# A change to a kernel

A Trainium2 kernel in raw Bass. Each change is traced through the code before it is run; then its result is given, and at the end why.

## The inputs

From the reference program:

~~~python
D_MODEL = 1024
BATCH = 1
SEQ = 256
DEPTH = 1
BRANCH_WIDTH = 512
N_BRANCH = 4
GDN_HEADS = 4
GDN_DK = 128
GDN_DV = 128
GDN_CONV = 4
GDN_CHUNK = 64
GDN_QK = GDN_HEADS * GDN_DK
GDN_V = GDN_HEADS * GDN_DV
CONF_WIDTH = BRANCH_WIDTH
CONF_KERNEL = 31
GMLP_WIDTH = BRANCH_WIDTH
GMLP_GROUPS = 4
GMLP_CHUNK = 128
SC_WIDTH = BRANCH_WIDTH
SC_KERNEL = 3
MOE_GROUPS = 8
MOE_PER_GROUP = 8
N_EXPERTS = MOE_GROUPS * MOE_PER_GROUP
MOE_TOPK = 2
D_EXPERT = 512
MOE_BLOCK = 256
EPS = 1e-6
SPLIT_SIZES = (GDN_QK, GDN_QK, GDN_V, GDN_V, GDN_HEADS, GDN_HEADS,
               2 * CONF_WIDTH, 2 * GMLP_WIDTH, 3 * SC_WIDTH, N_BRANCH * D_MODEL)
SPLIT_POINTS = tuple(int(p) for p in np.cumsum(SPLIT_SIZES)[:-1])
D_IN = int(sum(SPLIT_SIZES))
kernel_name = 'hybrid_gated_parallel_mixers_hier_moe'
~~~

The reference program's inputs, by name, type and shape:

~~~text
x: float32 [1, 256, 1024]
mix_norm_w: float32 [1, 1024]
w_in: float32 [1, 1024, 9736]
gdn_conv_w: float32 [1, 4, 1536]
gdn_A_log: float32 [1, 4]
gdn_dt_bias: float32 [1, 4]
gdn_norm_w: float32 [1, 128]
conf_conv_w: float32 [1, 31, 512]
conf_conv_b: float32 [1, 512]
conf_ln_w: float32 [1, 512]
conf_ln_b: float32 [1, 512]
gmlp_ln_w: float32 [1, 512]
gmlp_ln_b: float32 [1, 512]
gmlp_w_s: float32 [1, 4, 128, 128]
gmlp_b_s: float32 [1, 4, 128]
sc_conv_w: float32 [1, 3, 512]
w_branch: float32 [1, 4, 512, 1024]
w_out: float32 [1, 1024, 1024]
moe_norm_w: float32 [1, 1024]
router_grp: float32 [1, 1024, 8]
router_exp: float32 [1, 1024, 64]
w_gate: float32 [1, 64, 1024, 512]
w_up: float32 [1, 64, 1024, 512]
w_down: float32 [1, 64, 512, 1024]
final_norm_w: float32 [1024]
~~~

## The kernel

This version passes the check below. Parts that the changes do not touch are left out, as marked.

~~~python
import concourse.bass as bass
from concourse import mybir
from contextlib import ExitStack
def hybrid_trunk_kernel(nc, x, mix_norm_w, w_in, gdn_conv_w, gdn_A_log, gdn_dt_bias, gdn_norm_w,
                        conf_conv_w, conf_conv_b, conf_ln_w, conf_ln_b, gmlp_ln_w, gmlp_ln_b,
                        gmlp_w_s, gmlp_b_s, sc_conv_w, w_branch, w_out, moe_norm_w, router_grp,
                        router_exp, w_gate, w_up, w_down, final_norm_w, out):
    f32 = mybir.dt.float32
    f32r = mybir.dt.float32r
    u32 = mybir.dt.uint32
    ALU = mybir.AluOpType
    ACT = mybir.ActivationFunctionType
    AXX = mybir.AxisListType.X
    P = 128
    _, SEQ, D = x.shape
    NT = SEQ // P
    KC = D // P
    BW = w_branch.shape[2]
    NCH = BW // P
    H = gdn_A_log.shape[1]
    CH = 64
    TAPS = gdn_conv_w.shape[1]
    CTAPS = conf_conv_w.shape[1]
    STAPS = sc_conv_w.shape[1]
    NG = router_grp.shape[2]
    NE = router_exp.shape[2]
    EG = NE // NG
    FE = w_gate.shape[3]
    FC = FE // P
    EPS = 1e-6
    EB = 4
    SL = P // EB
    NB = NE // EB
    HK = KC // 2
    PB = 2 * HK + FC
    R = 6
    PIECE = KC * BW
    OQ, OK, OV, OZ = 0, BW, 2 * BW, 3 * BW
    OAB = 4 * BW
    OCA = OAB + 2 * H
    OCG = OCA + BW
    OGU, OGV = OCG + BW, OCG + 2 * BW
    OSB, OSC, OSX = OGV + BW, OGV + 2 * BW, OGV + 3 * BW
    OG = OSX + BW
    def gate_cols(i, half):
        return ("in", OG + i * D + half * BW)
    FRONT = [("in", OK), ("in", OQ), ("in", OV), ("in", OCA), ("in", OCG),
# ... lines 48 to 53 left out
    NF = len(FRONT)
    TOKEN_MAJOR = (PGV, PO0, PO1)
    EMPTIED_BY_ACT = (PK, PQ, PV, PCA, PCG, PSC, PG3A, PG3B, PG2A, PG2B, PG1A, PG1B, PG0A, PG0B)
    UNITS = [(m, h) for m in range(NF) for h in range(4 if FRONT[m][0] == "branch" else 2)]
    UNIT = {unit: u for u, unit in enumerate(UNITS)}
    NJ = 2 * NF
    NHI = 3
    LO_BY_DVE = (0, 1, 2)
    FRONT_SLOTS = (0, 1, 2, 4)
    def front_slot(m):
        return FRONT_SLOTS[(m - (NF - 4)) % 4]
    def front_full(m):
        return f"ring_full{front_slot(m)}", 16 * sum(1 for i in range(m + 1) if front_slot(i) == front_slot(m))
    FRONT_FULL = [16 * sum(1 for i in range(NF) if front_slot(i) == s) for s in range(R)]
    def job_used(j):
        m, h = divmod(j, 2)
        if m in TOKEN_MAJOR and h == 0:
            return "halves_used", TOKEN_MAJOR.index(m) + 1
        mine = [UNIT[unit] for unit in UNITS if unit[0] == m]
        return "proj_done", (mine[-1] if m in TOKEN_MAJOR else mine[(h + 1) * len(mine) // 2 - 1]) + 1
    def jobs_by(unit):
        m, h = unit
        units = 4 if FRONT[m][0] == "branch" else 2
        return 2 * m + (1 + h if m in TOKEN_MAJOR else (h + 1) * 2 // units)
    def lo_made(j):
        dve = j in LO_BY_DVE
        return ("lo_dve" if dve else "lo_pool"), sum(1 for i in range(j + 1) if (i in LO_BY_DVE) == dve)
    def units_through(m):
        return sum(1 for unit in UNITS if unit[0] <= m)
    def bank_free(u):
        act = UNITS[u][0] in EMPTIED_BY_ACT
        count = sum(1 for v in range(u + 1) if (UNITS[v][0] in EMPTIED_BY_ACT) == act)
        return ("proj_taken_act" if act else "proj_taken_dve"), count
    ctx = ExitStack()
    with ctx:
        def sb(name, shape, dt=f32):
            return ctx.enter_context(nc.sbuf_tensor(name, shape, dt))
        ONCE = {
# ... lines 92 to 98 left out
        class Signals(dict):
            def __missing__(self, name):
                for counter, events in ONCE.items():
                    if name in events:
                        self[name] = self[counter]
                        return self[name]
                self[name] = ctx.enter_context(nc.semaphore(name))
                return self[name]
            def at(self, name, n):
                for events in ONCE.values():
                    if name in events:
                        return self[name], events.index(name) + 1
                return self[name], n
        S = Signals()
        BLK = KC * P + 16
        NBLK = 20
        with (nc.sbuf_tensor("ring_parts", [P, R, PIECE], f32r) as ring_parts,
              nc.sbuf_tensor("arena_parts", [P, NBLK, BLK], f32r) as arena_parts):
# ... lines 117 to 119 left out
        conf_pad = sb("conf_pad", [P, NCH, CTAPS - 1 + SEQ])
        def hi_buffer(j):
            o = (j % NHI) * (PIECE // 2)
            return ring_parts[:, 5, o:o + PIECE // 2] if o < PIECE else ring_parts[:, 3, 0:PIECE // 2]
        def chunks(m):
            return NCH if FRONT[m][0] == "branch" else KC
        def hi_part(j):
            m = j // 2
            k = chunks(m) // 2 if m in TOKEN_MAJOR else chunks(m)
            return hi_buffer(j).rearrange("p (k n) -> p k n", k=k)
        def lo_part(j, of=ring_parts):
            m, h = divmod(j, 2)
            w = of[:, front_slot(m), :].rearrange("p (k n) -> p k n", k=chunks(m))
            if m in TOKEN_MAJOR:
                return w[:, h * chunks(m) // 2:(h + 1) * chunks(m) // 2, :]
            n = PIECE // chunks(m) // 2
            return w[:, :, h * n:(h + 1) * n]
        def weights(j):
            return lo_part(j, ring)
        def plain(a):
            return a.bitcast(f32)
        def blk(n, width=NCH * SEQ):
            return arena[:, n, 0:width]
        def cht(n):
            return blk(n).rearrange("p (c t) -> p c t", c=NCH)
        def tht(n):
            return blk(n).rearrange("p (t h d) -> p t h d", t=NT, h=H)
        def thf(n):
            return blk(n).rearrange("p (a d) -> p a d", d=P)
        def padded(n, pad):
            return blk(n, NCH * (pad + SEQ)).rearrange("p (c t) -> p c t", c=NCH)
        k_in, q_in, v_in = padded(0, TAPS - 1), padded(2, TAPS - 1), padded(4, TAPS - 1)
        k_ch, q_ch, v_ch = cht(1), cht(3), cht(5)
        k_tok, q_tok, vb_tok = tht(0), tht(2), tht(4)
        kbg_tok, qd_tok = tht(1), tht(3)
# ... lines 155 to 157 left out
        Q_ = tht(12)
        A_, U_ = tht(13), tht(13)
        AT = tht(8)
        T_, V_ = tht(2), tht(3)
        u_tok = tht(5)
        wT = tht(7)
# ... lines 164 to 175 left out
        def blk_lo(n):
            return arena_parts[:, n, 0:NCH * SEQ].rearrange("p (c t) -> p c t", c=NCH)
        BRANCH_LO = (blk_lo(14), blk_lo(6), blk_lo(15), blk_lo(14))
# ... lines 179 to 195 left out
        NM = 6
# ... lines 197 to 205 left out
        NPRM = 3 * TAPS + CTAPS + STAPS + 3
        RQ, RK, RV = 0, TAPS, 2 * TAPS
        RC = 3 * TAPS
        RS = RC + CTAPS
        RCB = RS + STAPS
        RLW, RLB = RCB + 1, RCB + 2
# ... lines 212 to 214 left out
        def sm(n):
            a = cursor[0]
            cursor[0] += n
            return small[:, a:a + n]
# ... lines 219 to 241 left out
        def th(a):
            return a.rearrange("p (t h) -> p t h", t=NT)
        bank = [ctx.enter_context(nc.psum_tensor(f"bank{i}", [P, 512], f32)) for i in range(8)]
        def bank4(b):
            return bank[b][:, :].rearrange("p (h d) -> p h d", h=4)
        X0, X1, Y0, Y1 = 4, 5, 6, 7
        x2 = arena[:, 2:4, 0:D]
        xm = arena[:, 4:6, 0:D]
        xmT = arena[:, 7:9, 0:D].rearrange("p a (k t) -> p a k t", k=HK)
        xgT = blk(6).rearrange("p (k s) -> p k s", k=KC)
        gate_t = blk(7)[:, 0:FE]
        hid = blk(7)[:, FE:2 * FE]
        hidT = blk(8)[:, 0:FE].rearrange("p (j s) -> p j s", j=FC)
        y_sb = blk(9)
        moe_w = arena[:, 13, 0:D]
        fin_w = arena[:, 11, 0:D]
        w_rt = blk(12)[:, 0:KC * (NG + NE)].rearrange("p (k e) -> p k e", k=KC)
        tabs = blk(10)[:, 0:4 * NT * NE].rearrange("p (n t e) -> p n t e", n=4, t=NT)
        assigned, weight, slot, tmp64 = tabs[:, 0], tabs[:, 1], tabs[:, 2], tabs[:, 3]
        onehot = blk(14)[:, 0:NT * P].rearrange("p (t e s) -> p t e s", t=NT, e=EB)
        onehot_w = blk(14)[:, NT * P:2 * NT * P].rearrange("p (t e s) -> p t e s", t=NT, e=EB)
        scatter = blk(15)[:, 0:NT * P]
        lg = blk(15)[:, 512:512 + NT * (NG + NE)].rearrange("p (t e) -> p t e", t=NT)
        zeros = conf_pad[:, 0, 0:P]
        upper_strict = sb("upper_strict", [P, P])
        iota_s = sb("iota_s", [P, SL])
        npass_f = sb("npass_f", [P, 8])
        npass_i = sb("npass_i", [P, 2], mybir.dt.int32)
        acc = [[bank[2 * t + n] for n in range(2)] for t in range(NT)]
        y_out = arena[:, 16:18, 0:D]
        r8 = conf_pad[:, 1, 0:16 * NT * 8].rearrange("p (n t e) -> p n t e", t=NT, e=8)
        best_index = sb("best_index", [P, 2, NT, 8], u32)
        grp_exp = sb("grp_exp", [P, NT, NG])
        block = ctx.enter_context(nc.Block())
        @block.sync
        def _(sp):
            for t in range(NT):
                sp.dma_start(x_sb[:, t, :], x[0, t * P:(t + 1) * P, :]).then_inc(S[f"x_loaded{t}"], 16)
            for m, (kind, c) in enumerate(FRONT):
                slot_m = ring[:, front_slot(m), :]
                if m >= 4:
                    sp.wait_ge(*S.at("proj_done", units_through(m - 4)))
                if kind == "in":
                    src = w_in[0, :, c:c + BW].rearrange("(p k) n -> p k n", k=KC)
                    dst = slot_m.rearrange("p (k n) -> p k n", k=KC)
                elif kind == "branch":
                    src = w_branch[0, c].rearrange("(k p) n -> p k n", p=P)
                    dst = slot_m.rearrange("p (k n) -> p k n", k=NCH)
                else:
                    src = w_out[0, :, c:c + BW].rearrange("(k p) n -> p k n", p=P)
                    dst = slot_m.rearrange("p (k n) -> p k n", k=KC)
                sp.dma_start(dst, src).then_inc(S[f"ring_full{front_slot(m)}"], 16)
                if m == 0:
                    for n, o in ((RQ, 0), (RK, BW), (RV, 2 * BW)):
                        sp.dma_start(prm_rows[n:n + TAPS, :], gdn_conv_w[0, :, o:o + BW]).then_inc(S["prm_loaded"], 16)
                    sp.dma_start(prm_rows[RC:RC + CTAPS, :], conf_conv_w[0]).then_inc(S["prm_loaded"], 16)
                    sp.dma_start(prm_rows[RS:RS + STAPS, :], sc_conv_w[0]).then_inc(S["prm_loaded"], 16)
                    for n, v in ((RCB, conf_conv_b), (RLW, conf_ln_w), (RLB, conf_ln_b)):
                        sp.dma_start(prm_rows[n:n + 1, :], v).then_inc(S["prm_loaded"], 16)
                    sp.dma_start(ws_sb, gmlp_w_s[0].rearrange("g i j -> i g j")).then_inc(S["ws_loaded"], 16)
            FREED_BY = (NF - 4, NF - 3, NF - 2, NF - 2, NF - 1, NF - 1)
            def batch(it, b, first=False):
                for j in range(PB):
                    dst = ring[:, j % R, :]
                    if j < 2 * HK:
                        w = w_up if j % 2 else w_gate
                        kp = j // 2
                        src = w[0, bass.ds(b * EB, EB)].rearrange(
                            "e (p k) n -> p e k n", k=KC)[:, :, 2 * kp:2 * kp + 2, :]
                        dst = dst.rearrange("p (e k n) -> p e k n", e=EB, k=2)
                    else:
                        src = w_down[0, bass.ds(b * EB, EB)].rearrange(
                            "e (p j) n -> p e j n", j=FC)[:, :, j - 2 * HK, :]
                        dst = dst.rearrange("p (e n) -> p e n", e=EB)
                    if first and j < R:
                        sp.wait_ge(*S.at("proj_done", units_through(FREED_BY[j])))
                    else:
                        sp.wait_ge(*S.at("ring_free", it * PB + (j - R + 1)))
                    sp.dma_start(dst, src).then_inc(S[f"ring_full{j % R}"], 16)
            batch(0, 0, first=True)
            with sp.Fori(1, NB) as b:
                batch(b, b)
            sp.wait_ge(*S.at("npass_ready", 1))
            n = sp.value_load(npass_i[0:1, 0:1], min_val=1, max_val=SEQ // SL)
            with sp.If(n > 1):
                with sp.Fori(1, n) as ps:
                    with sp.Fori(0, NB) as b:
                        batch(ps * NB + b, b)
        @block.gpsimd
        def _(pool):
            made = [0]
            def put(ins):
                made[0] += 1
                ins.then_inc(S["pool_chain"], 1)
                pool.wait_ge(*S.at("pool_chain", made[0]))
            def keep(t, pattern, base, cm, op=ALU.is_ge, fill=0.0):
                put(nc.gpsimd.affine_select(out=t, in_=t, compare_op=op, fill=fill, base=base,
                                            pattern=pattern, channel_multiplier=cm))
            NCK = P // CH
            def in_chunk(t):
                v = t.rearrange("p (b c) -> p b c", c=CH)
                keep(v, [[-CH, NCK], [0, CH]], 0, 1)
                keep(v, [[CH, NCK], [0, CH]], CH - 1, -1)
            put(nc.gpsimd.memset(ident[:, :], 0.0))
            keep(ident[:, :], [[-1, P]], 0, 1, ALU.not_equal, 1.0)
            nc.gpsimd.memset(ones[:, :], 1.0).then_inc(S["ident_ready"], 1)
            nc.gpsimd.memset(mhalf, -0.5)
            put(nc.gpsimd.memset(same_chunk[:, :], 1.0))
# ... lines 350 to 352 left out
            for t in (k_in, q_in, v_in):
                nc.gpsimd.memset(t[:, :, 0:TAPS - 1], 0.0)
            put(nc.gpsimd.memset(conf_pad[:, :, 0:CTAPS - 1], 0.0))
            for t, sign, strict in ((up_incl, 1, 0), (lo_incl, -1, 0), (lo_strict, -1, 1)):
                put(nc.gpsimd.tensor_copy(t[:, :], same_chunk[:, :]))
# ... lines 358 to 360 left out
            put(nc.gpsimd.memset(merge_lo[:, :], 0.0))
            for n in range(NM):
                s = 1 << n
                v = merge[:, n, :].rearrange("p (b h c) -> p b h c", h=2, c=s)[:, :, 1, :]
# ... lines 365 to 371 left out
            put(nc.gpsimd.iota(iota_s[:, :], pattern=[[1, SL]], base=0, channel_multiplier=0,
                               allow_small_or_imprecise_dtypes=True))
            pool.sem_inc(S["masks_ready"], 1)
            def split_lo(first, last):
                for j in range(2 * first, 2 * last + 2):
                    if j not in LO_BY_DVE:
                        pool.wait_ge(*S.at("hi_ready", j))
                        nc.gpsimd.tensor_tensor(lo_part(j), weights(j), plain(hi_part(j)),
                                                ALU.subtract).then_inc(S["lo_pool"], 1)
            pool.wait_ge(*S.at("ws_taken", 1))
            nc.gpsimd.affine_select(out=wcT[:, :, :], in_=wcT[:, :, :], compare_op=ALU.is_ge, fill=0.0, base=0,
                                    pattern=[[0, H], [1, P]], channel_multiplier=-1).then_inc(S["wc_ready"], 1)
            def power(ready, done, dst, src):
                pool.wait_ge(*S.at(ready, 1))
                nc.gpsimd.tensor_tensor(dst, src, mhalf[:, 0:src.shape[-1]], ALU.pow).then_inc(S[done], 1)
            split_lo(PQ, PV)
            power("ssk_ready", "rk_ready", rk, ssk)
# ... lines 389 to 403 left out
        def _(pe):
# ... lines 405 to 457 left out
            def tr(dst, src, n=P):
                return nc.tensor.transpose(dst, src, ident[0:n, 0:n])
# ... lines 460 to 466 left out
            def parameters():
                pe.wait_ge(*S.at("prm_loaded", 16 * 8))
                for c in range(NCH):
                    last = tr(bank[X0][:, c * 52:c * 52 + NPRM], prm_rows[:, c * P:(c + 1) * P], NPRM)
                last.then_inc(S["prm_done"], 1)
                pe.wait_ge(*S.at("ws_loaded", 16))
                for g in range(H):
                    last = tr(bank4(X1)[:, g, :], ws_sb[:, g, :])
                last.then_inc(S["ws_done"], 1)
            def beta_and_g():
                pe.wait_ge(*S.at("wab_split", 2))
                for t in range(NT):
                    ab_t = bank[Y0][:, t * 2 * H:(t + 1) * 2 * H]
                    for k in range(KC):
                        x_h, x_l = (v[:, k, t * P:(t + 1) * P] for v in (xnT_hi, xnT_lo))
                        w_h, w_l = w_abs_hi[:, k, :], w_abs_lo[:, k, :]
                        mm(ab_t, x_h, w_h, start=k == 0, stop=False)
                        mm(ab_t, x_h, w_l, start=False, stop=False)
                        last = mm(ab_t, x_l, w_h, start=False, stop=k == KC - 1)
                last.then_inc(S["ab_done"], 1)
            def decays():
                pe.wait_ge(*S.at("g_ready", 1))
                pe.wait_ge(*S.at("pads_ready", 1))
                for t in range(NT):
                    g_t = th(gl)[:, t, :]
                    mm(bank[Y1][:, t * 2 * H:t * 2 * H + H], up_incl[:, :], g_t, start=True, stop=True)
                    last = mm(bank[Y1][:, t * 2 * H + H:(t + 1) * 2 * H], same_chunk[:, :], g_t,
                              start=True, stop=True)
                last.then_inc(S["gc_done"], 1)
                pe.wait_ge(*S.at("prm_taken", 1))
                pe.wait_ge(*S.at("ws_taken", 1))
                for t in range(NT):
                    for h in range(H):
                        last = mm(bank4(X0 + t)[:, h, :], g_wide[:, t, h, :], up_incl[:, :], start=True, stop=True)
                last.then_inc(S["rows_done"], 1)
            COUNTS = {"kn_ready": NT, "qn_ready": NT, "vb_ready": NT, "decay_taken": NT, "KK_taken": NT * H}
            def transposes(ready, taken, done, dst0, src):
                pe.wait_ge(*S.at(ready, COUNTS.get(ready, 1)))
                for name in taken:
                    pe.wait_ge(*S.at(name, COUNTS.get(name, 1)))
                for t in range(NT):
                    for h in range(H):
                        last = tr(bank4(dst0 + t)[:, h, :], src(t, h))
                last.then_inc(S[done], 1)
            def products(waits, done, dst0, lhsT, rhs):
                for name, n in waits:
                    pe.wait_ge(*S.at(name, n))
                for t in range(NT):
                    for h in range(H):
                        last = mm(bank4(dst0 + t)[:, h, :], lhsT[:, t, h, :], rhs[:, t, h, :], start=True, stop=True)
                last.then_inc(S[done], 1)
            def merge_u(n):
                products([("QM_ready", n), ("T_ready", n), ("LT_taken" if n == 1 else "W_taken", 1 if n == 1 else n - 1)],
                         "U_done", Y0, QM, T_)
            def merge_w(n):
                waits = [("U_taken", n), ("AT_taken" if n == 1 else "W_taken", 1 if n == 1 else n - 1)]
                if n < NM - 1:
                    products(waits, "TU_done", X0, V_, U_)
                products(waits, "TUt_done", Y0, U_, V_)
            def solve():
                products([("vb_ready", NT), ("W_taken", NM - 1)], "u_done", X0, V_, vb_tok)
                products([("kbg_ready", 1)], "wT_done", Y0, kbg_tok, V_)
            def chunk_v(c):
                t, b = divmod(c, P // CH)
                r = slice(b * CH, (b + 1) * CH)
                pe.wait_ge(*S.at("wT_taken", 1))
                pe.wait_ge(*S.at("u_taken", 1))
                pe.wait_ge(*S.at("state_ready", c))
                pe.wait_ge(*S.at("mix_taken", NCH))
                for h in range(H):
                    last = mm(bank4(X0 + t)[r, h, :], wT[:, t, h, r], state[:, h, :], start=True, stop=True)
                last.then_inc(S["ws_state"], 1)
            def chunk_o(c):
                t, b = divmod(c, P // CH)
                r = slice(b * CH, (b + 1) * CH)
                pe.wait_ge(*S.at("vn_ready", c + 1))
                pe.wait_ge(*S.at("wT_taken", 1))
                pe.wait_ge(*S.at("kd_ready", 1))
                if c:
                    pe.wait_ge(*S.at("o_taken", c))
                    pe.wait_ge(*S.at("state_ready", c))
                for h in range(H):
                    if c:
                        mm(bank4(Y0)[r, h, :], qdT[:, t, h, r], state[:, h, :], start=True, stop=False)
                    last = mm(bank4(Y0)[r, h, :], AT[r, t, h, r], vn_tok[r, t, h, :], start=c == 0, stop=True)
                last.then_inc(S["o_done"], 1)
                if c < 3:
                    for h in range(H):
                        last = mm(bank4(Y1)[:, h, :], k_tok[r, t, h, :], vn_tok[r, t, h, :], start=True, stop=True)
                    last.then_inc(S["state_add"], 1)
            def mixed():
                pe.wait_ge(*S.at("gm_ln", 1))
                pe.wait_ge(*S.at("wc_ready", 1))
                pe.wait_ge(*S.at("u_taken", 1))
                for g in range(H):
                    for t in range(NT):
                        o = (g % 2) * SEQ + t * P
                        last = mm(bank[X0 + g // 2][:, o:o + P], gm_v[:, t, g * P:(g + 1) * P], wcT[:, g, :],
                                  start=True, stop=True)
                last.then_inc(S["mix_done"], 1)
            def conf_fwd():
                pe.wait_ge(*S.at("cf_conv", NCH))
                pe.wait_ge(*S.at("o_taken", 4))
                pe.wait_ge(*S.at("state_ready", 3))
                for t in range(NT):
                    for c in range(NCH):
                        last = tr(bank4(Y0 + t)[:, c, :], conf_acc[:, c, t * P:(t + 1) * P])
                last.then_inc(S["cfT_done"], 1)
            def conf_back():
                pe.wait_ge(*S.at("cf_norm", NT))
                for c in range(NCH):
                    for t in range(NT):
                        last = tr(bank[Y0 + c // 2][:, (c % 2) * SEQ + t * P:(c % 2) * SEQ + (t + 1) * P],
                                  cf_tok[:, t, c, :])
                last.then_inc(S["cfB_done"], 1)
            def o_back():
                pe.wait_ge(*S.at("on_ready", 1))
                for h in range(H):
                    for t in range(NT):
                        last = tr(bank[X0 + h // 2][:, (h % 2) * SEQ + t * P:(h % 2) * SEQ + (t + 1) * P],
                                  o_tok[:, t, h, :])
                last.then_inc(S["oT_done"], 1)
# ... lines 589 to 658 left out
            with pe.Fori(0, n) as ps:
                with pe.Fori(0, NB) as b:
                    it = ps * NB + b
                    pe.wait_ge(*S.at("onehot_ready", it + 1))
                    pe.wait_ge(*S.at("y_taken_act", it + 1))
                    pe.wait_ge(*S.at("y_taken_dve", it + 1))
                    for k in range(KC):
                        for t in range(NT):
                            last = mm(bank4(Y0 + k // HK)[:, k % HK, :], xm[:, t, k * P:(k + 1) * P],
                                      onehot[:, t].rearrange("p e s -> p (e s)"), start=t == 0, stop=t == NT - 1)
                        if k % HK == HK - 1:
# ... lines 670 to 676 left out
                    for j in range(2 * HK):
                        w = ring[:, j % R, :].rearrange("p (e k n) -> p e k n", e=EB, k=2)
                        dst = bank[X1] if j % 2 else bank[X0]
                        if j == 0:
                            pe.wait_ge(*S.at("xg_taken_act", it + 1))
                            pe.wait_ge(*S.at("xg_taken_dve", it + 1))
                        pe.wait_ge(*S.at(f"ring_full{j % R}", it * (16 * PB // R) + FRONT_FULL[j % R] + 16 * (j // R + 1)))
                        for kk in range(2):
                            k = 2 * (j // 2) + kk
                            for e in range(EB):
                                rows = slice(e * SL, (e + 1) * SL)
                                last = mm(dst[rows, :], xgT[:, k, rows], w[:, e, kk, :],
                                          start=k == 0, stop=k == KC - 1)
                        last.then_inc(S["ring_free"], 1)
                    pe.wait_ge(*S.at("hid_ready", it + 1))
                    for j in range(FC):
                        last = tr(bank4(X0)[:, j, :], hid[:, j::FC])
                    last.then_inc(S["hidT_done"], 1)
                    pe.wait_ge(*S.at("hidT_taken", it + 2))
                    for j in range(FC):
                        m = 2 * HK + j
                        w = ring[:, m % R, :].rearrange("p (e n) -> p e n", e=EB)
                        pe.wait_ge(*S.at(f"ring_full{m % R}", it * (16 * PB // R) + FRONT_FULL[m % R] + 16 * (m // R + 1)))
                        for n2 in range(2):
                            for e in range(EB):
                                rows = slice(e * SL, (e + 1) * SL)
                                last = mm(bank[Y0 + n2][rows, :], hidT[:, j, rows],
                                          w[:, e, n2 * BW:(n2 + 1) * BW], start=j == 0, stop=j == FC - 1)
                        last.then_inc(S["ring_free"], 1)
                    pe.wait_ge(*S.at("y_taken_act", it + 2))
                    pe.wait_ge(*S.at("y_taken_dve", it + 2))
                    for t in range(NT):
                        for n2 in range(2):
                            last = mm(acc[t][n2][:, :], scatter[:, t * P:(t + 1) * P],
                                      y_sb[:, n2 * BW:(n2 + 1) * BW], start=False, stop=False)
                    last.then_inc(S["summed"], 1)
            for t in range(NT):
                for n2 in range(2):
                    last = mm(acc[t][n2][:, :], zeros, y_sb[:, n2 * BW:(n2 + 1) * BW],
                              start=False, stop=True)
            last.then_inc(S["sum_closed"], 1)
        @block.vector
        def _(dve):
            V = nc.vector
            made = [0]
            def do(ins):
                made[0] += 1
                ins.then_inc(S["dve_chain"], 1)
                return made[0]
            def need(n):
                dve.wait_ge(*S.at("dve_chain", n))
            def link(ins):
                need(do(ins))
            def tell(ins, name):
                ins.then_inc(S[name], 1)
            def wait(name, n=1):
                dve.wait_ge(*S.at(name, n))
            def wide(v, n):
                return v.unsqueeze(2).to_broadcast([P, v.shape[1], n])
            def rows(m, n):
                return m.unsqueeze(1).to_broadcast([P, n, m.shape[-1]])
            def conv(src, dst, row, taps, name=None, chunks=range(NCH), first=0, last=None):
                last = taps if last is None else last
                at = {}
                for j in range(first, last):
                    for c in chunks:
# ... lines 743 to 748 left out
                        else:
                            ins = V.scalar_tensor_tensor(dst[:, c, :], x_j, w_j, dst[:, c, :], ALU.mult, ALU.add)
                        if name and j == last - 1 and c == chunks[-1]:
                            tell(ins, name)
                            wait(name)
# ... lines 754 to 756 left out
            def split_lo(j):
                if j:
                    wait("hi_ready", j)
                name, _ = lo_made(j)
                tell(V.tensor_tensor(lo_part(j), weights(j), plain(hi_part(j)), ALU.subtract), name)
            def split_y(n, y, m_before):
                if m_before is not None:
                    wait("proj_done", UNIT[m_before, 3] + 1)
                tell(V.tensor_copy(src_hi[:, :, :], y), "y_hi")
                wait("y_hi", n)
                tell(V.tensor_tensor(BRANCH_LO[4 - n if n < 4 else 0], y, plain(src_hi[:, :, :]), ALU.subtract), "y_split")
# ... lines 768 to 810 left out
            def silu(ch, t2, name):
                wait(name + "_tanh")
                tell(V.scalar_tensor_tensor(ch, t2, 1.0, ch, ALU.add, ALU.mult), name + "_act")
# ... lines 814 to 830 left out
            def norm(name, ssx):
                wait(f"sq{name}_done")
                link(V.tensor_reduce(ssx, squares, AXX, ALU.add))
                tell(V.tensor_scalar(ssx, ssx, 0.25, EPS, ALU.mult, ALU.add), f"ss{name}_ready")
# ... lines 835 to 842 left out
            tell(V.tensor_tensor(thf(1), thf(0), wide(bgk, P), ALU.mult), "kbg_ready")
# ... lines 844 to 856 left out
                tell(V.tensor_tensor(vb_tok[:, t], bank4(X0 + t), wide(th(e1)[:, t, :], P), ALU.mult), "vb_ready")
# ... lines 858 to 866 left out
            def conf_part():
                if conf_parts:
                    c0, j = conf_parts.pop(0)
                    conv(conf_pad, conf_acc, RC, CTAPS, None, range(c0, c0 + 2), j, min(j + 4, CTAPS))
# ... lines 871 to 886 left out
            for h in range(2):
# ... lines 888 to 890 left out
                tell(V.tensor_tensor(cx[:, 2 * h:2 * h + 2, STAPS - 1:], workA[:, 2 * h:2 * h + 2, :],
                                     bank[u % 4][:, :].rearrange("p (c t) -> p c t", c=2), ALU.mult), "proj_taken_dve")
            wait("LT_taken")
            wait("qdT_ready")
            link(V.tensor_tensor(thf(3), thf(12), rows(merge[:, 0, :], NT * H), ALU.mult))
            link(V.scalar_tensor_tensor(thf(3), thf(3), -1.0, rows(ident[:, :], NT * H), ALU.mult, ALU.add))
            link(V.tensor_tensor(thf(2), thf(11), rows(merge_lo[:, :], NT * H), ALU.mult))
            tell(V.scalar_tensor_tensor(thf(2), thf(2), -1.0, rows(ident[:, :], NT * H), ALU.mult, ALU.add), "T_ready")
            def merge_mask(n):
                wait("T_ready", 1)
                if n > 1:
                    wait("U_done", n - 1)
                tell(V.tensor_tensor(thf(11), thf(12), rows(merge[:, n, :], NT * H), ALU.mult), "QM_ready")
            def merge_take(n):
                if n < NM - 1:
                    wait("TU_done", n)
                wait("TUt_done", n)
                for t in range(NT):
                    if n < NM - 1:
                        last = V.tensor_tensor(T_[:, t], T_[:, t], bank4(X0 + t), ALU.subtract)
                        tell(last, "T_ready") if t else do(last)
                for t in range(NT):
                    last = V.tensor_tensor(V_[:, t], V_[:, t], bank4(Y0 + t), ALU.subtract)
                    tell(last, "W_taken") if t else do(last)
            def sc_out(h):
                u = UNIT[PSB, h]
                wait("proj_done", u + 1)
                w = workA[:, 2 * h:2 * h + 2, :]
                tell(V.tensor_tensor(w, w, bank[u % 4][:, :].rearrange("p (c t) -> p c t", c=2), ALU.mult),
                     "proj_taken_dve")
# ... lines 921 to 934 left out
            GATES = {PW3: PG3A, PW2: PG2A, PW1: PG1A, PW0: PG0A}
# ... lines 936 to 959 left out
            GC = 0.7978845608028654
            def gelu_unit(n, m, h, dst):
                u = UNIT[m, h]
                ps = bank[u % 4][:, :]
                s = blk(16 + n // 2)[:, (n % 2) * 512:(n % 2 + 1) * 512]
                wait("gelu_sq", n + 1)
                link(V.tensor_scalar(s, s, 0.044715, 1.0, ALU.mult, ALU.add))
                tell(V.tensor_tensor(s, s, ps, ALU.mult), "gelu_in")
                wait("gelu_tanh", n + 1)
                tell(V.scalar_tensor_tensor(dst, s, 1.0, ps, ALU.add, ALU.mult), "proj_taken_dve")
            def layer_stats(src, t):
                link(V.bn_stats(bnst[:, 6 * t:6 * t + 6], src))
                link(V.bn_aggr(mv[:, 2 * t:2 * t + 2], bnst[:, 6 * t:6 * t + 6]))
# ... lines 973 to 990 left out
            def chunk_new(c):
                t, b = divmod(c, P // CH)
                r = slice(b * CH, (b + 1) * CH)
                if c == 0:
                    wait("u_taken")
                    tell(V.tensor_copy(vn_tok[r, t], u_tok[r, t]), "vn_ready")
                else:
                    wait("ws_state", c)
                    tell(V.tensor_tensor(vn_tok[r, t], u_tok[r, t], bank4(X0 + t)[r], ALU.subtract), "vn_ready")
            def chunk_state(c):
                wait("state_add", c + 1)
                if c == 0:
                    tell(V.tensor_copy(state[:, :, :], bank4(Y1)), "state_ready")
                else:
                    wait("ws_state", c)
                    wait("o_done", c + 1)
                    link(V.tensor_tensor(state[:, :, :], state[:, :, :],
                                         wide(egl.rearrange("p (t h b) -> p t h b", t=NT, h=H)[:, c // 2, :, c % 2], P),
                                         ALU.mult))
                    tell(V.tensor_tensor(state[:, :, :], state[:, :, :], bank4(Y1), ALU.add), "state_ready")
            wait("U_done", NM - 1)
            chunk_new(0)
            conf_part()
# ... lines 1014 to 1070 left out
            for n in range(2):
                last = V.scalar_tensor_tensor(workA[:, 2 * n:2 * n + 2, :].rearrange("p c t -> p (c t)"), bank[X0 + n][:, :],
                                              w_gn, zbuf[:, 2 * n:2 * n + 2, :].rearrange("p c t -> p (c t)"),
                                              ALU.mult, ALU.mult)
                tell(last, "y0_ready") if n else do(last)
            for q in range(4):
                branch_unit(PW1, q)
# ... lines 1078 to 1086 left out
                tell(V.tensor_tensor(merged_lo[:, q // 2, 2 * (q % 2):2 * (q % 2) + 2, :], part, plain(hi),
                                     ALU.subtract), "merged_split")
            wait("xres_loaded", 32)
            for n, m in enumerate((PO0, PO1)):
                for t in range(NT):
                    u = UNIT[m, t]
                    wait("proj_done", u + 1)
                    o = x2[:, t, n * BW:(n + 1) * BW]
                    tell(V.scalar_tensor_tensor(o, bank[u % 4][:, :], 0.5, o, ALU.mult, ALU.add), "proj_taken_dve")
            link(V.memset(zeros, 0.0))
            for t in range(NT):
                wait("sq2_done", t + 1)
                tell(V.tensor_scalar(ss[:, t:t + 1], ss[:, t:t + 1], 1.0 / D, EPS, ALU.mult, ALU.add), "ss2_ready")
            wait("moew_loaded", 16)
            for t in range(NT):
                wait("rs2_ready", t + 1)
                tell(V.scalar_tensor_tensor(xm[:, t, :].rearrange("p (k q) -> p q k", k=KC),
                                            x2[:, t, :].rearrange("p (q k) -> p q k", k=KC), rs[:, t:t + 1],
                                            moe_w.rearrange("p (q k) -> p q k", k=KC), ALU.mult, ALU.mult), "xm_ready")
# ... lines 1106 to 1111 left out
            def by_group(v):
                return v.unsqueeze(2).to_broadcast([P, NT, NG, EG])
            def along(v, n=8):
                return v.to_broadcast([P, NT, n])
# ... lines 1116 to 1118 left out
            for t in range(NT):
                do(V.max(grp_max[:, t], lg[:, t, 0:NG]))
            need(made[0])
            for t in range(NT):
                do(V.max_index(best_index[:, 0, t], grp_max[:, t], lg[:, t, 0:NG]))
            tell(V.tensor_scalar(share[:, :, 0:1], grp_max[:, :, 0:1], -1.0, None, ALU.mult), "ngmax_ready")
            need(made[0])
# ... lines 1126 to 1131 left out
            for t in range(NT):
                do(V.max(exp_max[:, t], sel[:, t]))
            need(made[0])
            tell(V.tensor_tensor(share[:, :, 2:3], exp_max[:, :, 1:2], exp_max[:, :, 0:1], ALU.subtract), "gap_ready")
# ... lines 1136 to 1164 left out
            dve.sem_inc(S["y_taken_dve"], 1)
            n = dve.value_load(npass_i[0:1, 0:1], min_val=1, max_val=SEQ // SL)
            with dve.Fori(0, n) as ps:
                with dve.Fori(0, NB) as b:
# ... lines 1169 to 1185 left out
                    wait("gated", it + 1)
                    wait("ring_free", it * PB + 2 * HK)
                    V.scalar_tensor_tensor(hid, gate_t, 0.5, bank[X1][:, :], ALU.mult, ALU.mult).then_inc(S["hid_ready"], 1)
                    wait("ring_free", it * PB + PB)
                    V.tensor_copy(y_sb[:, BW:2 * BW], bank[Y1][:, :]).then_inc(S["y_taken_dve"], 1)
                V.tensor_scalar(slot, slot, float(-SL), None, ALU.add).then_inc(S["slots_moved"], 1)
                wait("slots_moved", ps + 1)
# ... lines 1193 to 1197 left out
            for t in range(NT):
                for n2 in range(2):
                    V.scalar_tensor_tensor(y_out[:, t, n2 * BW:(n2 + 1) * BW], acc[t][n2][:, :], rs[:, t:t + 1],
                                           fin_w[:, n2 * BW:(n2 + 1) * BW], ALU.mult, ALU.mult).then_inc(S["out_ready"], 1)
        @block.scalar
        def _(act):
            A = nc.scalar.activation
            def load(dst, src, name):
                act.dma_start(dst, src).then_inc(S[name], 16)
            def wait(name, n=1):
                act.wait_ge(*S.at(name, n))
            def tell(ins, name):
                ins.then_inc(S[name], 1)
# ... lines 1211 to 1228 left out
            def split_hi(unit=None):
                while jobs and (jobs[0] < NHI or unit and jobs[0] - NHI < jobs_by(unit)):
                    j = jobs.pop(0)
                    wait(*front_full(j // 2))
                    if j >= NHI:
                        wait(*job_used(j - NHI))
                    tell(A(hi_part(j), weights(j), ACT.Copy), "hi_ready")
# ... lines 1236 to 1243 left out
            def copy_unit(m, h, dst):
                u = UNIT[m, h]
                wait("proj_done", u + 1)
                tell(A(dst, bank[u % 4][:, :].rearrange("p (c t) -> p c t", c=2), ACT.Copy), "proj_taken_act")
                split_hi((m, h))
# ... lines 1249 to 1286 left out
            copy_unit(PCA, 0, conf_acc[:, 0:2, :])
            def take(done, dst0, dst, src, name):
                wait(*done)
                for t in range(NT):
                    ins = A(dst[:, t], bank4(src + t), ACT.Copy)
                    if t:
                        tell(ins, name)
# ... lines 1294 to 1312 left out
            def gate_unit(bi, g, h):
                m = (PG3A, PG2A, PG1A, PG0A)[bi] + g
                if bi > 1:
                    wait("gate_used", 4 * (bi - 2) + 2 * g + h + 1)
                u = UNIT[m, h]
                wait("proj_done", u + 1)
                A(tan[g][:, 2 * h:2 * h + 2, :], bank[u % 4][:, :].rearrange("p (c t) -> p c t", c=2), ACT.Tanh,
                  scale=0.5).then_inc(S["proj_taken_act"], 1)
                split_hi((m, h))
            def take_u(n):
                take(("U_done", n), 0, U_, Y0, "U_taken")
            take_u(1)
            split_hi((PSB, 1))
# ... lines 1326 to 1335 left out
            def gelu_act(n, m, h):
                u = UNIT[m, h]
                s = blk(16 + n // 2)[:, (n % 2) * 512:(n % 2 + 1) * 512]
                wait("proj_done", u + 1)
                if n == 0:
                    wait("proj_taken_dve", bank_free(UNIT[PW3, 3])[1])
                tell(A(s, bank[u % 4][:, :], ACT.Square), "gelu_sq")
                wait("gelu_in", n + 1)
                tell(A(s, s, ACT.Tanh, scale=0.7978845608028654), "gelu_tanh")
                split_hi((m, h))
            gelu_act(0, PGV, 0)
            take_u(5)
            gelu_act(1, PGV, 1)
            wait("TUt_done", NM - 1)
            load(bs_row, gmlp_b_s[0].rearrange("g i -> (g i)").rearrange("(a n) -> a n", a=1).to_broadcast([P, BW]), "bs_loaded")
            gelu_act(2, PGU, 0)
            gelu_act(3, PGU, 1)
            take(("u_done", 1), 0, u_tok, X0, "u_taken")
            wait("gm_ln")
            take(("wT_done", 1), 0, wT, Y0, "wT_taken")
            for t in range(NT):
                load(x_res[:, t, :], x[0, t * P:(t + 1) * P, :], "xres_loaded")
            load(w_rt[:, :, 0:NG], router_grp[0].rearrange("(p k) e -> p k e", k=KC), "rt_loaded")
            load(w_rt[:, :, NG:], router_exp[0].rearrange("(p k) e -> p k e", k=KC), "rt_loaded")
            def take_o(c):
                t, b = divmod(c, P // CH)
                r = slice(b * CH, (b + 1) * CH)
                wait("o_done", c + 1)
                tell(A(o_tok[r, t], bank4(Y0)[r], ACT.Copy), "o_taken")
            take_o(0)
            wait("proj_taken_dve", bank_free(UNIT[PGU, 0])[1])
# ... lines 1367 to 1410 left out
            for t in range(NT):
                wait("xmT_done", t + 1)
                tell(A(xmT[:, 0, :, t * P:(t + 1) * P], bank4(X0 + 2 * t), ACT.Copy), "xmT_act")
            share = r8[:, 8]
            wait("ngmax_ready")
# ... lines 1416 to 1419 left out
            wait("npass_ready")
            act.sem_inc(S["y_taken_act"], 1)
            act.sem_inc(S["hidT_taken"], 1)
            n = act.value_load(npass_i[0:1, 0:1], min_val=1, max_val=SEQ // SL)
            with act.Fori(0, n) as ps:
                with act.Fori(0, NB) as b:
                    it = ps * NB + b
                    wait("xg_done", it * 2 + 2)
                    A(xgT[:, 0:HK, :], bank4(Y0), ACT.Copy).then_inc(S["xg_taken_act"], 1)
                    wait("ring_free", it * PB + 2 * HK - 1)
                    A(gate_t, bank[X0][:, :], ACT.Tanh, scale=0.5).then_inc(S["gate_tanh2"], 1)
                    wait("hidT_done", it + 1)
                    A(hidT, bank4(X0), ACT.Copy).then_inc(S["hidT_taken"], 1)
                    wait("ring_free", it * PB + PB)
                    wait("summed", it + 1)
                    A(y_sb[:, 0:BW], bank[Y0][:, :], ACT.Copy).then_inc(S["y_taken_act"], 1)
            wait("sum_closed")
            for t in range(NT):
                for n2 in range(2):
                    ins = A(y_out[:, t, n2 * BW:(n2 + 1) * BW], acc[t][n2][:, :], ACT.Square,
                            accum_out=e2[:, t + NT * n2:t + NT * n2 + 1])
            tell(ins, "sq3_done")
            for t in range(NT):
# ... lines 1443 to 1445 left out
_INS = ['x', 'mix_norm_w', 'w_in', 'gdn_conv_w', 'gdn_A_log', 'gdn_dt_bias', 'gdn_norm_w', 'conf_conv_w',
        'conf_conv_b', 'conf_ln_w', 'conf_ln_b', 'gmlp_ln_w', 'gmlp_ln_b', 'gmlp_w_s', 'gmlp_b_s', 'sc_conv_w',
        'w_branch', 'w_out', 'moe_norm_w', 'router_grp', 'router_exp', 'w_gate', 'w_up', 'w_down', 'final_norm_w']
def kernel(**inputs):
    import numpy as _np
    import concourse.bacc as _bacc
    from concourse.bass_utils import run_bass_kernel_spmd as _run
    nc = _bacc.Bacc("TRN2", target_bir_lowering=False, num_devices=1)
    arrays, args = {}, []
    for name in _INS:
        a = _np.ascontiguousarray(inputs[name])
        arrays[f"in_{name}"] = a
        args.append(nc.dram_tensor(f"in_{name}", a.shape, mybir.dt.from_np(a.dtype), kind="ExternalInput").ap())
    out = nc.dram_tensor("out_x", inputs["x"].shape, mybir.dt.float32, kind="ExternalOutput").ap()
# ... lines 1460 to 1463 left out
~~~

## The check

Each version is built for the chip and then run in the instruction-level simulator with its race detector on. The run must end, and the outputs must be finite and agree with the reference within bounds. A version can fail by a data race, a semaphore race, a deadlock, NaN or inf, wrong values, a read of memory that it has not written, or a refusal by the build. The simulator fills memory that was never written with NaN and refuses most reads of bytes that still belong to an earlier tile. The race detector takes semaphore waits and drains, with what follows from them, as order. Queue order serves between TensorE's matmuls and transposes, except in the row-tile case below; on another engine it does not order a compute instruction's write after an earlier compute instruction's read, whatever the distance. It also counts as data races, when nothing orders them, two engines on one PSUM bank and 32-partition quadrant, reads included; two matmuls from different row tiles of one tiling mode into one bank and quadrant; and two Pool instructions in which different Q7 cores both read or both write the same 16 partitions, the cores being counted from each operand's start partition. A wait on an engine's compute instruction covers its earlier compute instructions. Most reads of SBUF or PSUM bytes last written under another tensor's name are refused, padding included.

## Change 1, to the kernel above

~~~diff
--- before.py
+++ after.py
@@ -19,6 +19,7 @@
     NCH = BW // P
     H = gdn_A_log.shape[1]
     CH = 64
+    NCK = P // CH
     TAPS = gdn_conv_w.shape[1]
     CTAPS = conf_conv_w.shape[1]
     STAPS = sc_conv_w.shape[1]
@@ -262,7 +263,8 @@
         onehot_w = blk(14)[:, NT * P:2 * NT * P].rearrange("p (t e s) -> p t e s", t=NT, e=EB)
         scatter = blk(15)[:, 0:NT * P]
         lg = blk(15)[:, 512:512 + NT * (NG + NE)].rearrange("p (t e) -> p t e", t=NT)
-        zeros = conf_pad[:, 0, 0:P]
+        zero_w = conf_pad[:, 2, 0:P // 2].bitcast(mybir.dt.bfloat16)
+        zero_x = conf_pad[:, 3, 0:BW // 2].bitcast(mybir.dt.bfloat16)
         upper_strict = sb("upper_strict", [P, P])
         iota_s = sb("iota_s", [P, SL])
         npass_f = sb("npass_f", [P, 8])
@@ -337,7 +339,6 @@
             def keep(t, pattern, base, cm, op=ALU.is_ge, fill=0.0):
                 put(nc.gpsimd.affine_select(out=t, in_=t, compare_op=op, fill=fill, base=base,
                                             pattern=pattern, channel_multiplier=cm))
-            NCK = P // CH
             def in_chunk(t):
                 v = t.rearrange("p (b c) -> p b c", c=CH)
                 keep(v, [[-CH, NCK], [0, CH]], 0, 1)
@@ -515,17 +516,39 @@
                     for h in range(H):
                         last = mm(bank4(dst0 + t)[:, h, :], lhsT[:, t, h, :], rhs[:, t, h, :], start=True, stop=True)
                 last.then_inc(S[done], 1)
+            def chunk_products(waits, done, dst0, lhsT, rhs):
+                for name, n in waits:
+                    pe.wait_ge(*S.at(name, n))
+                for t in range(NT):
+                    for h in range(H):
+                        for b in range(NCK):
+                            r = slice(b * CH, (b + 1) * CH)
+                            last = mm(bank4(dst0 + t)[r, h, r], lhsT[r, t, h, r], rhs[r, t, h, r], start=True, stop=True)
+                last.then_inc(S[done], 1)
             def merge_u(n):
-                products([("QM_ready", n), ("T_ready", n), ("LT_taken" if n == 1 else "W_taken", 1 if n == 1 else n - 1)],
+                chunk_products([("QM_ready", n), ("T_ready", n), ("LT_taken" if n == 1 else "W_taken", 1 if n == 1 else n - 1)],
                          "U_done", Y0, QM, T_)
             def merge_w(n):
                 waits = [("U_taken", n), ("AT_taken" if n == 1 else "W_taken", 1 if n == 1 else n - 1)]
                 if n < NM - 1:
-                    products(waits, "TU_done", X0, V_, U_)
-                products(waits, "TUt_done", Y0, U_, V_)
+                    chunk_products(waits, "TU_done", X0, V_, U_)
+                chunk_products(waits, "TUt_done", Y0, U_, V_)
             def solve():
-                products([("vb_ready", NT), ("W_taken", NM - 1)], "u_done", X0, V_, vb_tok)
-                products([("kbg_ready", 1)], "wT_done", Y0, kbg_tok, V_)
+                pe.wait_ge(*S.at("vb_ready", NT))
+                pe.wait_ge(*S.at("kbg_ready", 1))
+                pe.wait_ge(*S.at("W_taken", NM - 1))
+                for t in range(NT):
+                    for h in range(H):
+                        for b in range(NCK):
+                            r = slice(b * CH, (b + 1) * CH)
+                            last = mm(bank4(X0 + t)[r, h, :], V_[r, t, h, r], vb_tok[r, t, h, :], start=True, stop=True)
+                last.then_inc(S["u_done"], 1)
+                for t in range(NT):
+                    for h in range(H):
+                        for b in range(NCK):
+                            r = slice(b * CH, (b + 1) * CH)
+                            last = mm(bank4(Y0 + t)[:, h, r], kbg_tok[r, t, h, :], V_[r, t, h, r], start=True, stop=True)
+                last.then_inc(S["wT_done"], 1)
             def chunk_v(c):
                 t, b = divmod(c, P // CH)
                 r = slice(b * CH, (b + 1) * CH)
@@ -702,18 +725,18 @@
                                 rows = slice(e * SL, (e + 1) * SL)
                                 last = mm(bank[Y0 + n2][rows, :], hidT[:, j, rows],
                                           w[:, e, n2 * BW:(n2 + 1) * BW], start=j == 0, stop=j == FC - 1)
+                            if j == FC - 1 and n2 == 0:
+                                last.then_inc(S["y_half_done"], 1)
                         last.then_inc(S["ring_free"], 1)
-                    pe.wait_ge(*S.at("y_taken_act", it + 2))
-                    pe.wait_ge(*S.at("y_taken_dve", it + 2))
-                    for t in range(NT):
-                        for n2 in range(2):
+                    for n2 in range(2):
+                        pe.wait_ge(*S.at("y_taken_dve" if n2 else "y_taken_act", it + 2))
+                        for t in range(NT):
                             last = mm(acc[t][n2][:, :], scatter[:, t * P:(t + 1) * P],
                                       y_sb[:, n2 * BW:(n2 + 1) * BW], start=False, stop=False)
                     last.then_inc(S["summed"], 1)
             for t in range(NT):
                 for n2 in range(2):
-                    last = mm(acc[t][n2][:, :], zeros, y_sb[:, n2 * BW:(n2 + 1) * BW],
-                              start=False, stop=True)
+                    last = mm(acc[t][n2][:, :], zero_w, zero_x, start=False, stop=True)
             last.then_inc(S["sum_closed"], 1)
         @block.vector
         def _(dve):
@@ -1093,7 +1116,8 @@
                     wait("proj_done", u + 1)
                     o = x2[:, t, n * BW:(n + 1) * BW]
                     tell(V.scalar_tensor_tensor(o, bank[u % 4][:, :], 0.5, o, ALU.mult, ALU.add), "proj_taken_dve")
-            link(V.memset(zeros, 0.0))
+            do(V.memset(conf_pad[:, 2, 0:P // 2], 0.0))
+            link(V.memset(conf_pad[:, 3, 0:BW // 2], 0.0))
             for t in range(NT):
                 wait("sq2_done", t + 1)
                 tell(V.tensor_scalar(ss[:, t:t + 1], ss[:, t:t + 1], 1.0 / D, EPS, ALU.mult, ALU.add), "ss2_ready")
@@ -1430,7 +1454,7 @@
                     A(gate_t, bank[X0][:, :], ACT.Tanh, scale=0.5).then_inc(S["gate_tanh2"], 1)
                     wait("hidT_done", it + 1)
                     A(hidT, bank4(X0), ACT.Copy).then_inc(S["hidT_taken"], 1)
-                    wait("ring_free", it * PB + PB)
+                    wait("y_half_done", it + 1)
                     wait("summed", it + 1)
                     A(y_sb[:, 0:BW], bank[Y0][:, :], ACT.Copy).then_inc(S["y_taken_act"], 1)
             wait("sum_closed")
~~~

### Trace

1. The diff, hunk by hunk.
 - `NCK = P // CH` = 2 moves from the Pool body to the top of the kernel.
 - `zeros` (conf_pad channel 0, 128 floats) becomes `zero_w` (channel 2, 64 floats seen as 128 bf16) and `zero_x` (channel 3, 256 floats seen as 512 bf16).
 - New `chunk_products`: `merge_u` and `merge_w` use it for banks 4 to 7 with 64-row diagonal blocks.
 - `solve` is rewritten: u goes into banks 4, 5 and wT into banks 6, 7, each split over b = 0, 1. The `kbg_ready` wait moves to the front.
 - Expert loop: new semaphore `y_half_done`; the scatter matmuls run n2 outermost with one wait per half.
 - The closing matmuls use `zero_w` and `zero_x`.
 - Vector: one memset becomes two.
 - Scalar: `ring_free` at it*PB+PB becomes `y_half_done` at it+1.

2. `NCK`. The Pool body's `in_chunk` closes over the outer name, and `P // CH` = 128 // 64 = 2 as before. `chunk_products` and `solve` can now see it as well.

3. Zero operands: shapes and bytes. `conf_pad` is [128, 4, 30+256], so a channel holds 286 floats. `0:64` and `0:256` both fit. The bf16 views are [128,128] and [128,512], a legal stationary and moving operand, and the output is 512 fp32, one bank. `r8` takes channel 1 only, 16*2*8 = 256 floats, so it does not meet channels 2 or 3.
 Who writes them before the read? `do(V.memset(conf_pad[:, 2, 0:P // 2], 0.0))` and the linked memset of channel 3, under the name `conf_pad`. The link waits on the second, which covers the first. The `xm_ready` instructions follow that wait, and the expert loop's matmuls read `xm`, so the closing matmuls come later still. The earlier Vector convolution reads of channels 2 and 3 precede many `dve_chain` waits, among them `link` in the router preparation; a wait on an engine's compute instruction covers its earlier compute instructions. The printed lines show no use of the old name `zeros`; parts left out cannot be read.

4. `chunk_products`, partitions. For t=0, h=0, b=0: output bank4(6)[0:64, 0, 0:64], operands on partitions 0 to 63, so row tile 0 and column tile 0, quadrants 0 and 1. For b=1: output [64:128, 0, 64:128], operands on 64 to 127, row tile 64, quadrants 2 and 3. Do two row tiles share a bank and quadrant? They share the bank but not a quadrant. The next trip, h=1, b=0, is row tile 0 again in quadrants 0 and 1. The last, t=1, h=3, b=1, is bank 7, quadrants 2 and 3. So in this helper quadrants stay with one row tile each.
 `start=True` clears written-bits of the bank in the quadrants written, not data. Each group is a single matmul, so losing the bits of a finished neighbour does no harm.

5. `chunk_products`, stale columns. Its output omits blocks [0:64, h, 64:128] and [64:128, h, 0:64]. `take_u` still copies the whole of `bank4(src + t)`, and `merge_take` subtracts the whole bank from `T_` and `V_`. Does that spoil a result? The waits `LT_taken` and `AT_taken` show that these banks held earlier full transposes or products, so the bytes look written and under the same tensor name. Off-diagonal blocks of `U_`, `T_` and `V_` then hold whatever finite values the stale bytes give. All later readers in `merge_u`, `merge_w` and `solve` take only `[r, t, h, r]`, so those blocks are never multiplied in. Blockwise products equal the full ones since the matrices are masked to the chunk. The concern closes on `V_[r, t, h, r]` in `solve`.

6. `solve`, first part. `bank4(X0 + t)[r, h, :]` has output partitions r and operands on r: b=0 is row tile 0 in quadrants 0, 1; b=1 is row tile 64 in quadrants 2, 3. The waits `W_taken` at 5, `vb_ready` at 2 and `kbg_ready` at 1 stand before. `kbg_ready` is told by Vector before `vb_ready` in the printed order, so moving it forward makes no cycle.

7. `solve`, second part. The line is `mm(bank4(Y0 + t)[:, h, r], kbg_tok[r, t, h, :], V_[r, t, h, r], start=True, stop=True)`. Here the output partitions are `:`, all 128, and r is in the columns.
 - t=0, h=0, b=0: operands on partitions 0 to 63, K=64, M=128; row tile 0; bank 6, columns 0 to 63, quadrants 0 to 3.
 - t=0, h=0, b=1: operands on partitions 64 to 127; row tile 64; bank 6, columns 64 to 127, quadrants 0 to 3.
 - h=1, b=0: row tile 0 again, bank 6, columns 128 to 191.
 - last, t=1, h=3, b=1: row tile 64, bank 7, columns 448 to 511.
 Both b matmuls have the same tile size, 64 rows by 128 columns, hence one tiling mode. Is there a wait between them? The loop holds only `mm`; the single increment is `last.then_inc(S["wT_done"], 1)` after all sixteen. Does queue order serve? The check excepts row tiles. The Trainium skill's PSUM page says that two TensorE writes from different row tiles of one tiling mode into one bank and quadrant collide, that the guard goes by bank and quadrant, not by address, and that software must keep them apart. So b=0 and b=1 are an unordered pair in bank 6, all four quadrants.

8. Could an existing pattern make step 7 harmless? `chunk_o`'s state product also writes `bank4(Y1)[:, h, :]` from `k_tok[r, ...]`, but within one call r is fixed. Between calls c and c+1, `chunk_o` waits `state_ready` at c, which follows Vector's read of the bank. Its `qdT` and `AT` pair writes rows r from a 128-row and a 64-row tile, so two different modes. Neither is like the new loop, where tiles alternate without a wait.

9. Expert loop. PE tells `y_half_done` on the last matmul into bank Y0 at j=FC-1, n2=0, then writes bank Y1. Scalar waits for it+1 and reads bank Y0 only, so it shares no bank with the Y1 matmuls. At it=0 Scalar waits 1 and then `summed` at 1, as before. For n2=0 PE waits `y_taken_act` at it+2 and reads y_sb columns 0 to 511; for n2=1 it waits `y_taken_dve` at it+2 and reads 512 to 1023. Each half has its writer's signal. The next trip's Y0 matmuls wait `y_taken_act` at it+1 of that trip, the same count. Scalar's `hidT` rewrite waits on `hidT_done` of the next trip, so the dropped `ring_free` guarded nothing else printed.

10. Closing matmuls. K=128 bf16 zeros into the four accumulators, after the last scatter matmuls on full rows; one row tile, adding zero.

11. Weighing. The arithmetic is right and the waits balance, so deadlock and wrong values are not indicated. The certain fault, on every schedule, is the wT loop: matmuls of row tiles 0 and 64 in one tiling mode write bank 6 (then 7) in the same quadrants with nothing between them. It is met in `solve`, well before the expert loop. The forecast is a data race on a PSUM bank.

Verdict before the run: it fails with a data race (chance of passing: 6 in 100).

### Result

The version failed with a data race.

~~~text
PsumBankConflict: PSUM bank conflict (core 0): PE WRITE(bank6) and the earlier PE WRITE(bank6) both use PSUM bank 6, partitions 0-31, and nothing orders them: the earlier instruction is PE instruction #1605 and engine PE is only synchronized with PE instructions through #1492. PSUM collision: two Tensor Engine matmuls from different row tiles (stationary operands at SBUF partitions 0 and 64, tiling mode 64x128) write the same PSUM bank quadrant (partitions 0-127 and 0-127) without ordering. The PE array runs different row tiles of one tiling mode concurrently; on trn2 this is NRT error 1004 (PSUM_COLLISION) at 4 or more fp32 columns per matmul and silently wrong sums at 1-2 columns.
Prior Instruction I-2228 :  PE Matmult out=[dt.float32@bank6_set:[[512, 128], [1, 64]]] in=[dt.float32@arena_set+3120:[[20800, 64], [1, 64]], dt.float32@arena_set+1040:[[20800, 64], [1, 128]]] start_tensor_calc=True stop_tensor_calc=True tile_size=(64, 128) tile_position=(0, 0) 
Current Instruction I-2229 :  PE Matmult out=[dt.float32@bank6_set+64:[[512, 128], [1, 64]]] in=[dt.float32@arena_set+1334384:[[20800, 64], [1, 64]], dt.float32@arena_set+1332240:[[20800, 64], [1, 128]]] start_tensor_calc=True stop_tensor_calc=True tile_size=(64, 128) tile_position=(64, 0) 
~~~

## Trying a fix

Step 7 found it: I-2228 at row tile 0 and I-2229 at row tile 64, mode 64x128, are its b=0 and b=1 writes of bank6. Each b needs its own bank; this layout needs no further semaphore.

~~~diff
--- before.py
+++ after.py
@@ -548,5 +548,6 @@
                         for b in range(NCK):
                             r = slice(b * CH, (b + 1) * CH)
-                            last = mm(bank4(Y0 + t)[:, h, r], kbg_tok[r, t, h, :], V_[r, t, h, r], start=True, stop=True)
+                            o = (t * H + h) * CH
+                            last = mm(bank[Y0 + b][:, o:o + CH], kbg_tok[r, t, h, :], V_[r, t, h, r], start=True, stop=True)
                 last.then_inc(S["wT_done"], 1)
             def chunk_v(c):
@@ -1377,5 +1378,9 @@
             take(("u_done", 1), 0, u_tok, X0, "u_taken")
             wait("gm_ln")
-            take(("wT_done", 1), 0, wT, Y0, "wT_taken")
+            wait("wT_done")
+            for b in range(NCK):
+                ins = A(thf(7)[:, :, b * CH:(b + 1) * CH],
+                        bank[Y0 + b][:, :].rearrange("p (a c) -> p a c", c=CH), ACT.Copy)
+            tell(ins, "wT_taken")
             for t in range(NT):
                 load(x_res[:, t, :], x[0, t * P:(t + 1) * P, :], "xres_loaded")
~~~

Bank 6 now takes only row tile 0 and bank 7 only row tile 64; W_taken orders both after earlier use. Eight blocks of 64 columns fill each 512-column bank, and Scalar's two copies restore wT[:, t, h, r] with one wT_taken. The risk is a misplaced block, or a fault hidden later in the closing bf16 matmuls or the expert loop; the counts there balance, so a pass is likely. Chance of passing: 84 in 100.

The patched version passed the check.

The pass confirms that separate banks remove the conflict and that the regrouped columns are read back correctly; the patched version was not run on a chip. It cures the fault with no added wait and gives up no part of the change. "Each b needs its own bank" is too strong: a wait between two passes over b would also order them. "Bank 6 now takes only row tile 0" holds inside the wT loop alone, since `chunk_products` writes it from both.

## Why change 1 failed

The rule stands in the check's text and the Trainium skill's PSUM page: different row tiles of one mode may not write one bank and quadrant unordered, even at disjoint columns. Before the change, `products` contracted over all 128 partitions, so these lines used a single row tile and queue order served. At 64 columns per matmul, the message and that page predict error 1004 on the chip; not run there.

The trace in hindsight. The forecast was right, by the right cause. Step 7 decided it. The supporting remarks in steps 3 and 8 are inexact, without touching the verdict. Step 3 names `link` in the router preparation as a wait after the convolution reads, but in the printed order the router work comes after the two memsets, so only waits ahead of the memsets can order those reads before them. Step 8 is off by one: call c+1 of `chunk_o` waits `state_ready` at c+1, which is the count that follows Vector's read of call c's product. Step 5 rested partly on left-out lines (what `AT_taken` and `LT_taken` cover), and so did step 3 (the PE wait before the expert loop). The patched version keeps `chunk_products`, the zero operands and `y_half_done` and passes, so the check accepts those on the inputs tested. Step 4's contrast also holds: there the output rows follow `r`, so the row tiles stay in separate quadrants.

To carry over. When a matmul is split along its contraction rows into blocks that run as different row tiles of one tiling mode, check for each product whether the output partitions move with the block; if two row tiles write a common quadrant of one bank, give each its own PSUM bank or put a wait between them.
